# A change to a kernel

A Trainium2 kernel in raw Bass. Each change is traced through the code before it is run; then its result is given, and at the end why.

## The inputs

From the reference program:

~~~python
D_MODEL = 1024
BATCH = 1
SEQ = 1024
DEPTH = 2
Q_BLOCK = 128
NEG_INF = -1e30
MLA_HEADS = 8
MLA_Q_LORA = 256
MLA_KV_LORA = 128
MLA_NOPE_DIM = 64
MLA_ROPE_DIM = 32
MLA_V_DIM = 64
MLA_QK_DIM = MLA_NOPE_DIM + MLA_ROPE_DIM
ROPE_THETA = 10000.0
CONV_CHANNELS = 512
CONV_WIDTH = 31
MIX0_IN = MLA_Q_LORA + MLA_KV_LORA + MLA_ROPE_DIM + 2 * CONV_CHANNELS
MIX0_OUT = MLA_HEADS * MLA_V_DIM + CONV_CHANNELS
NSA_HEADS = 16
NSA_KV_GROUPS = 2
NSA_HEADS_PER_GROUP = NSA_HEADS // NSA_KV_GROUPS
NSA_HEAD_DIM = 64
NSA_KV_WIDTH = NSA_KV_GROUPS * NSA_HEAD_DIM
NSA_IN = NSA_HEADS * NSA_HEAD_DIM + 6 * NSA_KV_WIDTH + 3 * NSA_HEADS
CMP_BLOCK = 32
CMP_STRIDE = 16
CMP_HIDDEN = 128
SLC_BLOCK = 64
SLC_TOP_N = 8
WINDOW = 256
FORCE_SCORE = 1e4
MOE_GROUPS = 4
MOE_EXPERTS_PER_GROUP = 8
MOE_EXPERTS = MOE_GROUPS * MOE_EXPERTS_PER_GROUP
MOE_TOP_K = 2
MOE_HIDDEN = 256
MOE_ROW_BLOCK = 128
kernel_name = "hybrid_mla_conformer_nsa_hmoe"
~~~

The reference program's inputs, by name, type and shape:

~~~text
x: float32 [1, 1024, 1024]
positions: int32 [1, 1024]
norm_mix: float32 [2, 1024]
norm_ffn: float32 [2, 1024]
mix0_w_in: float32 [1, 1024, 1440]
mla_q_a_norm: float32 [1, 256]
mla_w_uq: float32 [1, 256, 768]
mla_kv_a_norm: float32 [1, 128]
mla_w_ukv: float32 [1, 128, 1024]
mla_q_norm: float32 [1, 96]
mla_k_norm: float32 [1, 96]
conv_dw_w: float32 [1, 31, 512]
conv_dw_b: float32 [1, 512]
conv_ln_g: float32 [1, 512]
conv_ln_b: float32 [1, 512]
mix0_w_out: float32 [1, 1024, 1024]
nsa_w_in: float32 [1, 1024, 1840]
nsa_q_norm: float32 [1, 64]
nsa_k_norm_cmp: float32 [1, 64]
nsa_k_norm_slc: float32 [1, 64]
nsa_k_norm_win: float32 [1, 64]
nsa_cmp_pe_k: float32 [1, 32, 64]
nsa_cmp_w1_k: float32 [1, 2048, 128]
nsa_cmp_w2_k: float32 [1, 128, 64]
nsa_cmp_pe_v: float32 [1, 32, 64]
nsa_cmp_w1_v: float32 [1, 2048, 128]
nsa_cmp_w2_v: float32 [1, 128, 64]
nsa_w_out: float32 [1, 1024, 1024]
moe_router_group: float32 [2, 1024, 4]
moe_router_group_b: float32 [2, 4]
moe_router_expert: float32 [2, 1024, 32]
moe_router_expert_b: float32 [2, 32]
moe_w_gate: float32 [2, 32, 1024, 256]
moe_w_up: float32 [2, 32, 1024, 256]
moe_w_down: float32 [2, 32, 256, 1024]
~~~

## The kernel

This version passes the check below. Parts that the changes do not touch are left out, as marked.

~~~python
from contextlib import ExitStack
import numpy as np
import concourse.bass as bass
from concourse import mybir
F32 = mybir.dt.float32
I32 = mybir.dt.int32
U32 = mybir.dt.uint32
ALU = mybir.AluOpType
ACT = mybir.ActivationFunctionType
X_AXIS = mybir.AxisListType.X
P = 128
SEQ = 1024
TILES = SEQ // P
TILE_ORDER = (0, 7, 1, 6, 2, 5, 3, 4)
D = 1024
CHUNKS = D // P
# ... lines 17 to 20 left out
MLA_HEADS = 8
Q_LORA = 256
KV_LORA = 128
NOPE = 64
ROPE = 32
HALF = ROPE // 2
V_DIM = 64
QK = NOPE + ROPE
# ... lines 29 to 43 left out
    def sb(self, name, shape, dt=F32):
        return self.stack.enter_context(self.nc.sbuf_tensor(f"{self.name}_{name}", shape, dt))
    def ps(self, name, shape=(P, BANK)):
        return self.stack.enter_context(self.nc.psum_tensor(f"{self.name}_{name}", list(shape), F32))
    def sem(self, name):
        s = self.stack.enter_context(self.nc.semaphore(f"{self.name}_{name}"))
        Phase.numbers.append(s.num)
        return s
# ... lines 52 to 60 left out
        self.eng, self.sem, self.n = eng, sem, 0
# ... lines 62 to 65 left out
def over(ap, shape):
    return ap.broadcast_to(list(shape))
# ... lines 68 to 85 left out
def first_norm(nc, x_rows, x_here, gain, gain_here, ident, ones, h_cols, scratch, taps_rows, small_rows, pos_rows, small_here,
               taps, small_cols):
    with Phase(nc, "norm0") as ph:
# ... lines 89 to 93 left out
        small_ps = ph.ps("small")
# ... lines 95 to 101 left out
        with nc.Block() as block:
# ... lines 103 to 133 left out
            def _(act):
# ... lines 135 to 142 left out
                def copy_half(t):
                    act.wait_ge(turned, t + 1)
                    act.activation(h_cols[:, 0:4, t * P:(t + 1) * P], bank(t, 0).rearrange("p (c n) -> p c n", c=4),
                                   ACT.Copy).then_inc(copied_act, 1)
# ... lines 147 to 156 left out
            def _(dve):
# ... lines 158 to 162 left out
                def scale(t):
                    dve.wait_ge(x_here[t], 16)
                    dve.wait_ge(rstd_ready, t + 1)
                    if t == 0:
                        dve.wait_ge(gain_here, 16)
                    if t >= 3:
                        dve.wait_ge(turned, t - 2)
                    dve.scalar_tensor_tensor(out=h_rows[:, t % 3, :], in0=x_rows[:, t, :], scalar=rstd[:, t:t + 1],
                                             in1=gain[:, :], op0=ALU.mult, op1=ALU.mult).then_inc(rows_ready, 1)
# ... lines 172 to 212 left out
def mix0_input(nc, h_cols, w_in, w_in_here, latents, lat_sum, conv, gated, taps, bias, pos, sin, cos, scratch, sig, ident, diag):
    HALVES = SEQ // BANK
    WIDTH = TILES * HALF
    with Phase(nc, "mix0in") as ph:
# ... lines 217 to 225 left out
        with nc.Block() as block:
            @block.gpsimd
            def _(pool):
                for j in range(HALF):
                    pool.memset(freq[:, j:j + 1], float(ROPE_THETA ** (-j / HALF))).then_inc(freq_set, 1)
# ... lines 231 to 259 left out
            def _(act):
# ... lines 261 to 265 left out
                def latent(t):
# ... lines 267 to 272 left out
                    act.activation(latents[:, t, :], lat[t % 2][:, 0:LATENT], ACT.Copy).then_inc(lat_copied, 1)
# ... lines 274 to 288 left out
            def _(dve):
                def reduce_angles():
# ... lines 291 to 293 left out
                    dve.wait_ge(freq_set, HALF)
# ... lines 295 to 308 left out
                    dve.engine_nop().then_inc(angles, 1)
# ... lines 310 to 330 left out
def project_out(nc, name, layer, o_cols, w_view, x_rows, early_w, early_here, ident, logits, h_dram, x_kept, A, held, mask_room=None,
# ... lines 332 to 339 left out
    with Phase(nc, name) as ph:
# ... lines 341 to 343 left out
        gain_cols = ph.sb("gain_cols", [P, CHUNKS])
# ... lines 345 to 362 left out
        with nc.Block() as block:
            @block.sync
            def _(sp):
                sp.dma_start(gain_cols[:, :], A["norm_ffn"][layer].rearrange("(p c) -> p c", c=CHUNKS)).then_inc(route_here, 16)
# ... lines 367 to 387 left out
            def _(pool):
                pool.wait_ge(route_here, LOADS)
                for c in range(CHUNKS):
                    pool.tensor_scalar(route_w[:, c, :], route_w[:, c, :], gain_cols[:, c:c + 1], 1.0,
# ... lines 392 to 438 left out
            def _(act):
                def copy_half(t):
# ... lines 441 to 443 left out
                    act.activation(x_cols[:, t % 2, 0:4, :].rearrange("p c n -> p (c n)"), turn[0][:, :],
                                   ACT.Copy).then_inc(copied_act, 1)
# ... lines 446 to 462 left out
            def _(dve):
# ... lines 464 to 478 left out
                def scale(t):
                    dve.wait_ge(rstd_ready, t + 1)
                    if t == 0:
                        dve.wait_ge(gain_here, 16)
                    if t >= 3:
                        dve.wait_ge(stored[t % 3], 16 * (t // 3))
                    dve.scalar_tensor_tensor(out=h_rows[:, t % 3, :], in0=x_rows[:, t, :], scalar=rstd[:, t:t + 1],
                                             in1=gain[:, :], op0=ALU.mult, op1=ALU.mult).then_inc(rows_ready, 1)
# ... lines 487 to 494 left out
                for t in range(TILES):
                    if t + 1 < TILES:
                        add(t + 1, 0)
                    if t:
                        copy_half(t - 1)
                        scale(t - 1)
# ... lines 501 to 509 left out
                        masks.distances(dve, 2 * t + 1)
                    if masks and t == 4:
                        masks.end_distances(dve)
                copy_half(TILES - 1)
                statistic(TILES - 1)
# ... lines 515 to 526 stand in the diff
    diag = tap_diagonals(conv_out_cols)
    with Phase(nc, "mlain") as ph:
        lat_rstd = ph.sb("lat_rstd", [P, 2, TILES])
        lat_cols = ph.sb("lat_cols", [P, 2, 3, P])
        qk = ph.sb("qk", [P, 2, HEADS2, QK])
        sq = ph.sb("sq", [P, 2, HEADS2, QK])
        ssum = ph.sb("ssum", [P, 2, HEADS2])
        rstd = ph.sb("rstd", [P, 2, HEADS2])
# ... lines 535 to 540 left out
        turn = [ph.ps(f"turn{i}") for i in range(2)]
        (folded, own, lat_rstd_ready, lat_ready, lat_turned, lat_copied, up_done, qk_copied, rope_copied, squared, reduced,
         mean_ready, rstd_ready, scaled, qk_ready, turned, out_act, causal_set, tapped, sum_ready, centred, conv_squared,
         conv_own, conv_mean, conv_rooted, conv_scaled, affine, conv_sig) = (ph.sem(n) for n in (
# ... lines 545 to 551 stand in the diff
            return slice(h * BANK, (h + 1) * BANK)
        with nc.Block() as block:
            @block.gpsimd
            def _(pool):
                pool.wait_ge(here, HERE)
# ... lines 557 to 564 stand in the diff
                                     ).then_inc(rope_copied, 1)
                    if t == 1:
                        pool.memset(causal[:, :], 0.0).then_inc(causal_set, 1)
# ... lines 568 to 573 stand in the diff
                    pe.wait_ge(lat_ready, 2 * (t + 1))
                    if t:
                        pe.wait_ge(lat_copied, t)
                    for c in range(3):
                        last = pe.transpose(lat_turn[:, c * P:(c + 1) * P], latents[:, t, c * P:(c + 1) * P], ident[:, :])
                    last.then_inc(lat_turned, 1)
                def up(t):
# ... lines 581 to 583 left out
                    for lo, hi in ((0, BANK), (BANK, UP)):
                        for c in range(2):
                            last = pe.matmul(q_up[:, lo:hi], lat_cols[:, t % 2, c, :], w_uq[:, c, lo:hi], start=(c == 0), stop=(c == 1))
# ... lines 587 to 589 left out
                    for h in range(2):
                        last = pe.matmul(kv_up[:, h * BANK:(h + 1) * BANK], lat_cols[:, t % 2, 2, :],
                                         w_ukv[:, h * BANK:(h + 1) * BANK], start=True, stop=True)
                    last.then_inc(up_done, 1)
                def columns(t):
                    pe.wait_ge(qk_ready, t + 1)
                    for g in range(GROUPS):
                        n = GROUPS * t + g
                        if n >= 2:
                            pe.wait_ge(out_act, n - 1)
                        for j in range(4):
                            last = pe.transpose(turn[n % 2][0:QK, j * P:(j + 1) * P], qk[:, t % 2, 4 * g + j, :], ident[:, :])
                        last.then_inc(turned, 1)
                def conv_sums(source, h):
                    for ct in range(CONV_TILES):
                        last = pe.matmul(conv_ps[:, :], ones[:, :], source[:, ct, part(h)], start=(ct == 0), stop=(ct == LAST))
                    last.then_inc(sum_ready, 1)
                def conv_taps(h, lo, hi):
# ... lines 608 to 611 left out
                    if hi == PE_TAPS:
                        last.then_inc(pe_tapped, 1)
# ... lines 614 to 642 left out
            def head_columns(n):
                t, g = n // GROUPS, n % GROUPS
                to = q_cols if g < GROUPS // 2 else k_cols
                h = 4 * (g % (GROUPS // 2))
                return to[0:QK, h:h + 4, t * P:(t + 1) * P]
            @block.scalar
            def _(act):
                def scale_latent(t):
                    for p, (lo, hi) in enumerate(((0, Q_LORA), (Q_LORA, Q_LORA + KV_LORA))):
                        act.activation(latents[:, t, lo:hi], latents[:, t, lo:hi], ACT.Copy,
                                       scale=lat_rstd[:, p, t:t + 1]).then_inc(lat_ready, 1)
                def copy_latent(t):
# ... lines 655 to 657 left out
                    act.activation(lat_cols[:, t % 2, :, :], lat_turn[:, 0:3 * P].rearrange("p (c n) -> p c n", c=3),
                                   ACT.Copy).then_inc(lat_copied, 1)
                def take(t):
                    act.wait_ge(up_done, 2 * t + 1)
                    if t >= 2:
                        act.wait_ge(turned, GROUPS * (t - 1))
                    act.activation(qk[:, t % 2, 0:MLA_HEADS, :], q_up[:, 0:UP].rearrange("p (h d) -> p h d", d=QK),
                                   ACT.Copy).then_inc(qk_copied, 1)
                    kv = kv_up[:, :].rearrange("p (h d) -> p h d", d=NOPE + V_DIM)
                    act.wait_ge(up_done, 2 * t + 2)
                    act.activation(qk[:, t % 2, MLA_HEADS:, 0:NOPE], kv[:, :, 0:NOPE], ACT.Copy).then_inc(qk_copied, 1)
                    act.activation(v_rows[:, t, :].rearrange("p (h d) -> p h d", d=V_DIM), kv[:, :, NOPE:],
                                   ACT.Copy).then_inc(qk_copied, 1)
                    act.wait_ge(qk_copied, 3 * t + 2)
                    act.wait_ge(rope_copied, t + 1)
                    if t >= 2:
# ... lines 674 to 684 stand in the diff
                        act.wait_ge(qk_ready, t - 1)
                    act.activation(rstd[:, t % 2, :], ssum[:, t % 2, :], ACT.Sqrt).then_inc(rstd_ready, 1)
                def conv_square(h):
                    for ct in range(CONV_TILES):
# ... lines 689 to 693 left out
                def conv_swish():
                    act.wait_ge(sum_ready, 2 * HALVES)
                    for n in range(HALVES * CONV_TILES):
                        h, ct = n // CONV_TILES, n % CONV_TILES
                        act.wait_ge(conv_scaled, n + 1)
                        act.activation(conv[:, ct, part(h)], conv[:, ct, part(h)], ACT.Identity,
                                       bias=ln_b[:, ct:ct + 1], scale=ln_g[:, ct:ct + 1]).then_inc(affine, 1)
# ... lines 701 to 728 left out
            def _(dve):
                def reduce(t):
                    b = t % 2
                    dve.wait_ge(squared, t + 1)
                    if t >= 2:
                        dve.wait_ge(rstd_ready, t - 1)
                    dve.tensor_reduce(ssum[:, b, :], sq[:, b], X_AXIS, ALU.add).then_inc(reduced, 1)
                    dve.wait_ge(reduced, 2 * t + 1)
# ... lines 737 to 764 stand in the diff
                def fold(h, done):
                    to = conv[:, CONV_TILES, part(h)]
                    dve.wait_ge(pe_tapped, h + 1)
                    dve.wait_ge(tapped, done)
# ... lines 769 to 777 left out
                    dve.tensor_scalar(conv_inv[:, part(h)], conv_ps[:, :], 1.0 / CONV, LN_EPS, ALU.mult, ALU.add).then_inc(conv_own, 1)
                    dve.wait_ge(conv_own, h + 1)
                    dve.reciprocal(conv_inv[:, part(h)], conv_inv[:, part(h)]).then_inc(conv_mean, 1)
                def conv_scale(h):
# ... lines 782 to 787 stand in the diff
                dve.reciprocal(lat_sum[:, :, :], lat_sum[:, :, :]).then_inc(own, 1)
                j = 0
                for j in range(TAPS_FIRST):
                    tap(j)
                fold(0, TAPS_FIRST)
                j = TAPS_FIRST
                dve.wait_ge(here, HERE)
                for t in range(TILES):
                    reduce(t)
                    if t < 4:
                        for _ in range(TAPS_BETWEEN[t][0]):
                            tap(j)
                            j += 1
                    if t == 4:
# ... lines 802 to 808 stand in the diff
                            j += 1
                    if t == 3:
                        fold(1, DVE_TAPS + 1)
                        conv_sum(dve, LAST, conv, tapped, DVE_TAPS + FOLDS)
# ... lines 813 to 820 left out
def attend(nc, name, steps, ident, loads=None, prepare=None, room=None):
    S = len(steps)
    BR = len(steps[0]["branches"])
# ... lines 824 to 830 left out
    groups = [[(r, lo, min(lo + 2, br["blocks"])) for r, br in enumerate(st["branches"])
               for lo in range(0, br["blocks"], 2)] for st in steps]
    PT_BUFS = max(len(g) for g in groups)
    first = np.cumsum([0] + [len(g) for g in groups]).tolist()
    flat = [(s, *g) for s, gs in enumerate(groups) for g in gs]
    by_act = [n % 4 != 2 for n in range(len(flat))]
    act_count = np.cumsum(by_act).tolist()
    dve_count = [n + 1 - c for n, c in enumerate(act_count)]
    def wide(s):
        return BR > 1 and steps[s]["branches"][0]["blocks"] * P > BANK
    with Phase(nc, name) as ph:
# ... lines 842 to 852 left out
        (scored, masked, bias_ready, exp_done, inv_ready, scaled, turned, copied_act, copied_dve, valued, added) = (
            ph.sem(n) for n in ("scored", "masked", "bias", "exp", "inv", "scaled", "turned", "copied_act",
                                "copied_dve", "valued", "added"))
        prepared = ph.sem("prepared")
        def part(s, r, h):
            return probs[:, s % BUFS, h, AT[r]:AT[r] + steps[s]["branches"][r]["blocks"] * P]
        def scores_of(s, r, h):
            return s_ps[h][:, r * BANK:r * BANK + steps[s]["branches"][r]["blocks"] * P]
# ... lines 861 to 867 left out
        with nc.Block() as block:
# ... lines 869 to 873 left out
            def _(pe):
# ... lines 875 to 879 left out
                def score(s, r):
                    st, br = steps[s], steps[s]["branches"][r]
# ... lines 882 to 891 left out
                def turn(n):
                    s, r, lo, hi = flat[n]
                    pe.wait_ge(scaled, SUB * s + 2 * (r + 1))
# ... lines 895 to 901 left out
                def value(n):
                    s, r, lo, hi = flat[n]
                    br = steps[s]["branches"][r]
# ... lines 905 to 932 left out
            def _(act):
                def exps(s, r, h):
# ... lines 935 to 937 left out
                    act.activation(part(s, r, h), part(s, r, h), ACT.Exp, bias=bias[:, b, i:i + 1], scale=steps[s]["scale"][h],
                                   accum_out=total[:, b, i:i + 1]).then_inc(exp_done, 1)
                def copy(to, source):
                    return act.activation(to, source, ACT.Copy)
# ... lines 942 to 956 left out
            def _(pool):
                for s in range(S):
                    for i in range(SUB):
# ... lines 960 to 963 left out
                        pool.tensor_scalar(part(s, r, h), part(s, r, h), inv[:, s % BUFS, i:i + 1],
                                           1.0 if gate is None else gate[h], ALU.mult, ALU.mult).then_inc(scaled, 1)
            @block.vector
            def _(dve):
# ... lines 968 to 977 left out
                def biased(s, r):
                    dve.wait_ge(masked, SUB * s + 2 * (r + 1))
                    b, at = s % BUFS, slice(2 * r, 2 * r + 2)
                    if steps[s]["minus"] is None:
                        dve.tensor_scalar(bias[:, b, at], top[:, b, at], -steps[s]["scale"][0], None, ALU.mult).then_inc(bias_ready, 1)
                    else:
                        dve.tensor_tensor(bias[:, b, at], top[:, b, at], steps[s]["minus"], ALU.mult).then_inc(bias_ready, 1)
# ... lines 985 to 1029 left out
def mla_attention(nc, q_cols, k_cols, v_rows, causal, o_cols, ident, rows_to_clear, loads):
    with Phase(nc, "mla") as ph:
        cleared = ph.sem("cleared")
        def clear_rows(sp, masked):
            for rows in rows_to_clear:
                for h in range(D // BANK):
                    sp.dma_start(rows[:, h * BANK:(h + 1) * BANK], causal[:, 0:BANK]).then_inc(cleared, 16)
            loads(sp, masked)
            sp.wait_ge(cleared, 16 * len(rows_to_clear) * (D // BANK))
        scale = QK ** -0.5
        steps = []
# ... lines 1041 to 1050 left out
GROUPS = 4
# ... lines 1052 to 1115 left out
def load_expert(eng, A, layer, e, w, here, down_free=None):
    gate, up, down = (A[n][layer] for n in ("moe_w_gate", "moe_w_up", "moe_w_down"))
    eng.dma_start(w[:, GATE, :], gate[bass.ds(e, 1)].rearrange("o (p c) f -> p (o c f)", p=P)).then_inc(here, 16)
    eng.dma_start(w[:, UP, :], up[bass.ds(e, 1)].rearrange("o (p c) f -> p (o c f)", p=P)).then_inc(here, 16)
    if down_free:
        eng.wait_ge(*down_free)
    eng.dma_start(w[:, DOWN, :].rearrange("p (c n) -> p c n", c=2), down[bass.ds(e, 1)].rearrange("o (c p) n -> p (o c) n", p=P)).then_inc(here, 16)
def load_place(eng, A, layer, i, order, w, w_here, down_free=None):
# ... lines 1124 to 1126 left out
def load_router(nc, layer, w, bias, here, A):
    with nc.allow_non_contiguous_dma(reason="small weights, once"):
        nc.sync.dma_start(w[:, :, 0:GROUPS], A["moe_router_group"][layer].rearrange("(p c) n -> p c n", p=P)).then_inc(here, 16)
        nc.sync.dma_start(w[:, :, GROUPS:], A["moe_router_expert"][layer].rearrange("(p c) n -> p c n", p=P)).then_inc(here, 16)
    nc.sync.dma_start(bias[:, 0:GROUPS], A["moe_router_group_b"][layer].partition_broadcast(P)).then_inc(here, 16)
    nc.sync.dma_start(bias[:, GROUPS:], A["moe_router_expert_b"][layer].partition_broadcast(P)).then_inc(here, 16)
# ... lines 1133 to 1135 left out
def route_and_experts(nc, name, layer, logits, w, w_here, ident, ones, index, order, order_ready, more, gates, extra_end, turn_no,
# ... lines 1137 to 1143 left out
    with Phase(nc, name) as ph:
        T, G4, E8 = TILES, GROUPS, PER_GROUP
        STEPS = SEQ // P
# ... lines 1147 to 1166 left out
        steps = ph.sb("steps", [P, STEPS])
# ... lines 1168 to 1175 left out
        inner = ph.sb("inner", [P, T, E8])
# ... lines 1177 to 1250 left out
        with nc.Block() as block:
# ... lines 1252 to 1350 left out
            def _(pe):
# ... lines 1352 to 1435 left out
                pe.matmul(total_ps[:, 0:EXPERTS], ones[:, :], so_far[:, :, T - 1], start=True, stop=True).then_inc(ranked, 1)
# ... lines 1437 to 1476 left out
            def _(act):
# ... lines 1478 to 1484 left out
                def weigh_y(n, b, gate):
                    act.wait_ge(down_done, n + (LEAD + 1))
                    act.activation(y[:, b, 0:BANK], y_ps[0][:, :], ACT.Copy, scale=gate).then_inc(y_act, 1)
# ... lines 1488 to 1516 left out
            def _(dve):
# ... lines 1518 to 1565 left out
                dve.tensor_tensor(parts[:, :, :], group, over(group_top[:, :].unsqueeze(2), (P, T, G4)),
                                  ALU.subtract).then_inc(exps_ready, 1)
# ... lines 1568 to 1575 left out
                dve.tensor_tensor(ratio[:, :], inner_top[:, 1, :], inner_top[:, 0, :], ALU.subtract).then_inc(exps_ready, 1)
# ... lines 1577 to 1710 left out
def second_norm(nc, x_rows, used, y_sent, gain_cols, gain_here, ident, h_cols, w_in, w_cmp_here,
                cmp_pair, pe_rows, pe_pair, pe_here, x_view, loads):
    HALF_TILES = TILES // 2
    with Phase(nc, "next") as ph:
# ... lines 1715 to 1730 left out
        with nc.Block() as block:
# ... lines 1732 to 1777 left out
            def _(act):
# ... lines 1779 to 1783 left out
                def scale(t):
                    act.wait_ge(mean_ready, t + 1)
                    act.activation(rstd[:, t:t + 1], mean[:, t:t + 1], ACT.Sqrt).then_inc(rstd_ready, 1)
                    act.wait_ge(rstd_ready, t + 1)
                    if t >= 2:
                        act.wait_ge(turned, t - 1)
                    act.activation(h_rows[:, t % 2, :], x_rows[:, t, :], ACT.Copy, scale=rstd[:, t:t + 1]).then_inc(rows_ready, 1)
# ... lines 1791 to 1825 left out
def moe(nc, layer, logits, more, ident, ones, h_dram, x_kept, y, spare_w, arena, held, pool_sems, A, load_next=None):
# ... lines 1827 to 1868 left out
SLOPES = [float(np.float32(2.0 ** (-8.0 * (h + 1) / NSA_HEADS))) for h in range(NSA_HEADS)]
# ... lines 1870 to 1882 left out
def nsa_inputs(nc, h_cols, w_in, w_q_here, w_kv_here, q_cols, k_cols, v_rows, cmp_pair, pe_pair, w1, w2, cmp_gain, cmp_here, k_cmp_pair,
# ... lines 1884 to 1889 left out
    with Phase(nc, "nsain") as ph:
# ... lines 1891 to 1902 left out
        both = KV_GROUPS * N_CMP
# ... lines 1904 to 1913 left out
        (gain_ready, cmp_done, cmp_copied, projected, copied, squared, reduced, own, rstd_ready, scaled,
         rows_ready, turned, out_act, out_dve) = (ph.sem(n) for n in (
             "gain", "cmp", "cmp_copied", "projected", "copied", "squared", "reduced", "own", "rstd",
             "scaled", "rows_ready", "turned", "out_act", "out_dve"))
        with nc.Block() as block:
# ... lines 1919 to 1924 left out
            def _(pe):
# ... lines 1926 to 1952 left out
                def columns(t):
                    pe.wait_ge(rows_ready, 3 * t + 1)
                    for g in range(GR):
# ... lines 1956 to 1958 left out
                        if n >= 3:
                            pe.wait_ge(out_dve if g == 1 else out_act, t if g == 1 else 2 * (t - 1) + (1 if g == 0 else 2))
# ... lines 1961 to 2004 left out
            def _(act):
# ... lines 2006 to 2009 left out
                def take_queries(t):
# ... lines 2011 to 2014 left out
                    act.activation(rows[:, b, 0:NSA_HEADS, :].rearrange("p h d -> p (h d)"), q_ps[:, :], ACT.Copy).then_inc(copied, 1)
                    act.wait_ge(copied, 4 * t + 1)
                    take_squares(t, 0)
                def take_keys_and_gates(t):
# ... lines 2019 to 2021 left out
                    act.activation(rows[:, b, NSA_HEADS:, :].rearrange("p (r h) d -> p r (h d)", r=2), kv[:, :, 0, :],
                                   ACT.Copy).then_inc(copied, 1)
                    act.activation(v_rows[:, t, :, :], kv[:, :, 1, :], ACT.Copy).then_inc(copied, 1)
# ... lines 2025 to 2027 left out
                    act.activation(gates[:, :, :, t].rearrange("p h r -> p r h"),
                                   gate_ps[:, 0:NSA_IN - GATES].rearrange("p (r h) -> p r h", r=BRANCHES),
                                   ACT.Copy).then_inc(copied, 1)
                def root(t, part):
                    act.wait_ge(own, 4 * t + 2 * (part + 1))
                    if t >= 2:
                        act.wait_ge(scaled, 2 * (t - 2) + part + 1)
                    act.activation(rstd[:, t % 2, PARTS[part]], total[:, PARTS[part]], ACT.Sqrt).then_inc(rstd_ready, 1)
                def columns(t):
                    for g in (0, 2):
                        act.wait_ge(turned, GR * t + g + 1)
                        act.activation(column_place(t, g), turn[g][:, :].rearrange("p (h n) -> p h n", h=4),
                                       ACT.Copy).then_inc(out_act, 1)
                def compress_sigmoid():
                    act.wait_ge(cubic_ready, 1)
                    act.activation(cube, cube, ACT.Sigmoid, scale=float(2 * np.sqrt(2 / np.pi))).then_inc(sig_ready, 1)
# ... lines 2044 to 2059 left out
            def _(dve):
                mine = Own(dve, own)
                def scale_gain():
                    dve.wait_ge(head_gain_here, 16 * 3)
                    for h in range(NSA_HEADS):
                        dve.tensor_scalar(gain[:, h, :], head_gain[:, 0, :], HD ** -0.5 / SLOPES[h], None, ALU.mult).then_inc(gain_ready, 1)
                def normalise(t, part):
# ... lines 2067 to 2076 left out
                    dve.tensor_tensor(rows[:, b, heads], rows[:, b, heads], over(rstd[:, b, heads].unsqueeze(2), (P, n, HD)),
                                      ALU.mult).then_inc(scaled, 1)
                    dve.wait_ge(scaled, 2 * t + part + 1)
                def columns(t):
                    b = t % 2
                    normalise(t, 0)
                    if t == 0:
                        dve.wait_ge(gain_ready, NSA_HEADS)
# ... lines 2085 to 2142 left out
def load_positions(eng, pe_rows, here, A):
    for k, kind in enumerate(("k", "v")):
        view = A[f"nsa_cmp_pe_{kind}"][0].rearrange("(h l) d -> l h d", h=2)
        for copy in range(2):
            eng.dma_start(pe_rows[:, k, :, copy * HD:(copy + 1) * HD], view).then_inc(here, 16)
COMPRESSION_LOADS = 7
def load_compression(eng, w1, w2, gain, here, A):
    for k, kind in enumerate(("k", "v")):
        w_view = A[f"nsa_cmp_w1_{kind}"][0].rearrange("(l d) n -> d l n", d=HD)
        for half in range(2):
            rows, ls = slice(half * HD, (half + 1) * HD), slice(half * CMP_HALF, (half + 1) * CMP_HALF)
            eng.dma_start(w1[rows, k], w_view[:, ls]).then_inc(here, 16)
        eng.dma_start(w2[:, k, :], A[f"nsa_cmp_w2_{kind}"][0]).then_inc(here, 16)
    eng.dma_start(gain[:, :], A["nsa_k_norm_cmp"][0].partition_broadcast(N_CMP)).then_inc(here, 16)
WINDOW_WIDTH = TILES * WIN_BLOCKS * P
SMALL_WIDTH = TILES * N_CMP + N_CMP + 2 * TILES * N_SLC
# ... lines 2159 to 2166 left out
class Masks:
    def __init__(self, ph, room, side, dram, A, stored):
        at = 0
        self.all, self.dram, self.A = room, dram, A
        self.near, at = room[:, 0:CAUSAL_WIDTH], CAUSAL_WIDTH
        self.window, at = room[:, at:at + WINDOW_WIDTH].rearrange("p (t n) -> p t n", t=TILES), at + WINDOW_WIDTH
# ... lines 2173 to 2175 left out
        at = SLOPE_WIDTH + SMALL_WIDTH
# ... lines 2177 to 2196 left out
    def distances(self, dve, t):
        at, width = causal_at(t), (t + 1) * P
        ends = slice(CMP_BLOCK - 1, SEQ, CMP_STRIDE)
        dve.tensor_scalar(self.near[:, at:at + width], self.key[:, 0:width], self.query[:, t:t + 1], None,
                          ALU.subtract).then_inc(self.dist, 1)
        dve.tensor_scalar(self.near_cmp[:, t, :], self.key[:, ends][:, 0:N_CMP], self.query[:, t:t + 1], None,
                          ALU.subtract).then_inc(self.dist, 1)
        first = max(t + 1 - WIN_BLOCKS, 0) * P
        dve.tensor_scalar(self.window[:, t, 0:width - first], self.key[:, first:width], self.query[:, t:t + 1], None,
                          ALU.subtract).then_inc(self.dist, 1)
# ... lines 2207 to 2212 left out
    def hide(self, pool):
# ... lines 2214 to 2226 left out
        pool.engine_nop().then_inc(self.fixed_set, 1)
# ... lines 2228 to 2236 left out
        pool.engine_nop().then_inc(self.pool_done, 1)
CHOSEN_EARLY = {5: (7, 3), 6: (6, 4)}
def leave_out(dve, g, t, near, chosen, left_out):
    at, n = causal_at(t), (t + 1) * P // SLC_BLOCK
# ... lines 2241 to 2244 left out
def compressed(nc, q_cols, k_cmp_pair, v_cmp_pair, near_cmp, seen_cmp, fixed, free, slopes, small_here, near_here, gates, near, chosen,
# ... lines 2246 to 2250 left out
    with Phase(nc, "cmpatt") as ph:
# ... lines 2252 to 2270 left out
        with nc.Block() as block:
# ... lines 2272 to 2325 left out
            def _(act):
# ... lines 2327 to 2334 left out
                def outputs(i):
                    for half in range(2):
                        act.wait_ge(valued, 2 * i + half + 1)
                        act.activation(o_all[:, i * SEQ + half * BANK:i * SEQ + (half + 1) * BANK], o_ps[half][:, :],
                                       ACT.Copy).then_inc(out_ready, 1)
# ... lines 2340 to 2342 left out
                for i in range(PAIRS):
# ... lines 2344 to 2347 left out
                    for half in range(2):
# ... lines 2349 to 2351 left out
                        act.activation(p_cols[:, i % 2, half * BANK:(half + 1) * BANK], t_ps[half][:, :], ACT.Copy).then_inc(copied, 1)
# ... lines 2353 to 2424 left out
def nsa_attention(nc, q_cols, k_cols, v_rows, near, chosen, left_out, window, slopes, gates, o_all, ident, loads, room):
    PER_GROUP_PAIRS = PAIRS // KV_GROUPS
    early = [t for ts in CHOSEN_EARLY.values() for t in ts]
    due = {i: (0, t) for i, t in enumerate(TILE_ORDER) if t not in early}
    spread = (PER_GROUP_PAIRS - 1) * TILES // TILES
    due.update({TILES + spread * i: (1, t) for i, t in enumerate(TILE_ORDER)})
# ... lines 2431 to 2439 left out
    steps = []
    for pair in range(PAIRS):
        g = pair * KV_GROUPS // PAIRS
        mine = slice(g * HD, (g + 1) * HD)
        for t in TILE_ORDER:
            start = max(t + 1 - WIN_BLOCKS, 0)
            at = causal_at(t)
            steps.append(dict(
                q=[q_cols[rows, pair * SEQ + t * P:pair * SEQ + (t + 1) * P] for rows in halves],
                scale=(SLOPES[2 * pair], SLOPES[2 * pair + 1]), minus=slopes[:, 2 * pair:2 * pair + 2, 1],
# ... lines 2450 to 2460 left out
    attend(nc, "nsaatt", steps, ident, loads, choose_blocks, room)
def nsa_w_in(arena):
    return arena[:, :].rearrange("p (c n) -> p c n", c=CHUNKS)
def load_nsa_w_in(sp, A, arena, w_in_here):
    w_in = nsa_w_in(arena)
    view = A["nsa_w_in"][0].rearrange("(p c) n -> p c n", c=CHUNKS)
    for (lo, hi), here in zip(((KC, KS), (0, KC), (KS, NSA_IN)), w_in_here):
        sp.dma_start(w_in[:, :, lo:hi], view[:, :, lo:hi]).then_inc(here, 16)
def layer1(nc, A, arena, w_in_here, x_rows, used, y_sent, gates, logits, ident, h_dram, x_before, x_kept, mask_dram, held):
# ... lines 2470 to 2472 left out
    with Phase(nc, "layer1") as ph:
# ... lines 2474 to 2484 left out
        with Phase(nc, "l1b") as first:
# ... lines 2486 to 2489 left out
            gain_cols = first.sb("gain_cols", [P, CHUNKS])
# ... lines 2491 to 2497 left out
            nc.sync.dma_start(gain_cols[:, :], A["norm_mix"][1].rearrange("(p c) -> p c", c=CHUNKS)).then_inc(gain_here, 16)
            load_positions(nc.sync, pe_rows, pe_here, A)
            def loads(sp):
                with nc.allow_non_contiguous_dma(reason="small, once"):
                    load_compression(sp, w1, w2, cmp_gain, cmp_here, A)
            for i, norm in enumerate(("nsa_q_norm", "nsa_k_norm_slc", "nsa_k_norm_win")):
                nc.sync.dma_start(head_gain[:, i, :], A[norm][0].partition_broadcast(P)).then_inc(head_gain_here, 16)
            second_norm(nc, x_rows, used, y_sent, gain_cols, gain_here, ident, h_cols, w_in, w_cmp_here,
# ... lines 2506 to 2508 left out
        with Phase(nc, "l1c") as mid:
# ... lines 2510 to 2516 left out
            with Phase(nc, "l1d") as inner:
                small = inner.sb("small", [P, SMALL_WIDTH])
                near_cmp, seen_cmp, fixed, free = small_masks(small)
                at = CAUSAL_WIDTH + WINDOW_WIDTH
                nc.sync.dma_start(small[:, :], mask_dram[:, at + SLOPE_WIDTH:]).then_inc(small_here, 16)
# ... lines 2522 to 2541 left out
def layer0(nc, A, x_rows, logits, ident, ones, rows_to_clear, h_dram, x_kept, mask_dram, held):
    q_cols = x_rows
    x_view = A["x"].rearrange("b (t p) d -> p (b t) d", p=P)
    with Phase(nc, "layer0") as ph:
        o_cols = ph.sb("o_cols", [P, CHUNKS * SEQ])
        o_view = o_cols[:, :].rearrange("p (c n) -> p c n", c=CHUNKS)
        k_cols = ph.sb("k_cols", [P, MLA_HEADS, SEQ])
        v_rows = ph.sb("v_rows", [P, TILES, MLA_HEADS * V_DIM])
        causal = ph.sb("causal", [P, SEQ])
        latents = o_cols[:, 0:TILES * LATENT].rearrange("p (t n) -> p t n", t=TILES)
        conv_cols = o_view[:, MLA_HEADS * V_DIM // P:, :]
        h_cols = k_cols
        v_flat = v_rows[:, :, :].rearrange("p t n -> p (t n)")
        with Phase(nc, "l0a") as inner:
            conv = inner.sb("conv", [P, CONV_TILES + 1, SEQ])
            gated_last = inner.sb("gated_last", [P, PAD + SEQ])
            gated = [v_flat[:, ct * (PAD + SEQ):(ct + 1) * (PAD + SEQ)] for ct in range(FIRST_TILES)] + [gated_last]
# ... lines 2559 to 2564 stand in the diff
                (0, TILES), (TILES, CONV_TILES), (TILES + CONV_TILES, CONV_TILES), (TILES + 2 * CONV_TILES, CONV_TILES),
                (TILES + 3 * CONV_TILES, LATENT // P)))
            taps_rows = causal[0:TAPS, 0:CONV]
            small_rows = causal[0:SMALL_ROWS, CONV:CONV + P]
            pos_rows = causal[0:TILES, CONV + P:CONV + 2 * P].bitcast(I32)
            lat_sum = inner.sb("lat_sum", [P, 2, TILES])
            sin = inner.sb("sin", [P, TILES, HALF])
            cos = inner.sb("cos", [P, TILES, HALF])
            small_here, mla_here = inner.sem("small_here"), inner.sem("mla_here")
            with Phase(nc, "l0b") as early:
                w_in = early.sb("w_in", [P, CHUNKS, MIX0_IN])
                gain = early.sb("gain", [P, D])
                w_here, gain_here = early.sem("w_here"), early.sem("gain_here")
                x_here = [early.sem(f"x_here{t}") for t in range(TILES)]
                sp = nc.sync
# ... lines 2580 to 2585 stand in the diff
                           small_here, taps, small_cols)
# ... lines 2587 to 2593 stand in the diff
        nc.sync.dma_start(out_w[:, :, :], w_view[:, :, 0:BANK]).then_inc(out_w_here, 16)
        def loads(sp, masked):
            per_pair = 2 * TILES
            for pair in range(MLA_HEADS // 2):
# ... lines 2598 to 2600 left out
        mla_attention(nc, q_cols, k_cols, v_rows, causal, o_cols, ident, rows_to_clear, loads)
# ... lines 2602 to 2604 left out
def trunk(nc, A, out):
# ... lines 2606 to 2610 left out
    with Phase(nc, "trunk") as ph:
        x_rows = ph.sb("x_rows", [P, TILES, D])
        ident = ph.sb("ident", [P, P])
        ones = ph.sb("ones", [P, P])
# ... lines 2615 to 2622 left out
        ahead = [nc.alloc_sbuf_tensor_at(f"ahead{i}", [P, 3, CHUNKS * HIDDEN], F32, offset=at)[:, :, :] for i, at in enumerate(places)]
        held = [Held(nc, 0, list(ahead))]
        layer0(nc, A, x_rows, logits, ident, ones, [h_dram[SEQ:, :]], h_dram, x_kept[0], mask_dram, held[0])
        arena = ph.sb("arena", [P, CHUNKS * NSA_IN])
        w_in_here = [nc.alloc_semaphore(f"w_in_here{n}") for n in range(3)]
        used = moe(nc, 0, logits, more, ident, ones, h_dram, x_kept[0], y, spare_w, arena, held[0], pool_sems[0], A,
# ... lines 2629 to 2634 left out
        used = moe(nc, 1, logits, more, ident, ones, h_dram, x_kept[1], y, spare_w, arena, held[1], pool_sems[1], A)
        end_results(nc, used, pool_sems[1]["y"][0])
NAMES = ["x", "positions", "norm_mix", "norm_ffn", "mix0_w_in", "mla_q_a_norm", "mla_w_uq", "mla_kv_a_norm",
         "mla_w_ukv", "mla_q_norm", "mla_k_norm", "conv_dw_w", "conv_dw_b", "conv_ln_g", "conv_ln_b", "mix0_w_out",
# ... lines 2639 to 2655 left out
~~~

## The check

Each version is built for the chip and then run in the instruction-level simulator with its race detector on. The run must end, and the outputs must be finite and agree with the reference within bounds. A version can fail by a data race, a semaphore race, a deadlock, NaN or inf, wrong values, a read of memory that it has not written, or a refusal by the build. The simulator fills memory that was never written with NaN and refuses most reads of bytes that still belong to an earlier tile.

## Change 1, to the kernel above

~~~diff
--- before.py
+++ after.py
@@ -515,12 +515,12 @@
                 scale(TILES - 1)
                 take_logits(TILES - 1)
 def mla_inputs(nc, latents, lat_sum, q_cols, k_cols, v_rows, conv, gated, taps, conv_bias, conv_out_cols, ln_g, ln_b,
-               w_uq, w_ukv, lat_gain, qk_gain, here, sin, cos, causal, ident, ones):
+               w_uq, w_ukv, lat_gain, qk_gain, gain_cols, here, sin, cos, causal, ident, ones):
     HEADS2 = 2 * MLA_HEADS
     UP = MLA_HEADS * QK
     HALVES = SEQ // BANK
     LAST = CONV_TILES - 1
-    HERE = 16 * 4
+    HERE = 16 * 6
     TAPS_FIRST = 8
     TAPS_BETWEEN = ((2, 1), (2, 1), (2, 1), (1, 1))
     FOLDS = HALVES
@@ -545,7 +545,7 @@
              "folded", "own", "lat_rstd", "lat_ready", "lat_turned", "lat_copied", "up", "qk_copied", "rope", "squared",
              "reduced", "mean", "rstd", "scaled", "qk_ready", "turned", "out_act", "causal_set", "tapped", "sums",
              "centred", "conv_squared", "conv_own", "conv_mean", "conv_rooted", "conv_scaled", "affine", "conv_sig"))
-        pe_tapped = ph.sem("pe_tapped")
+        pe_tapped, rotated, gain_ready = ph.sem("pe_tapped"), ph.sem("rotated"), ph.sem("gain_ready")
         GROUPS = HEADS2 // 4
         square = conv_out_cols
         def part(h):
@@ -557,8 +557,23 @@
                 for c in range(2):
                     pool.tensor_scalar(w_uq[:, c, :], w_uq[:, c, :], lat_gain[:, c:c + 1], 1.0, ALU.mult, ALU.mult).then_inc(folded, 1)
                 pool.tensor_scalar(w_ukv[:, :], w_ukv[:, :], lat_gain[:, 2:3], 1.0, ALU.mult, ALU.mult).then_inc(folded, 1)
+                def rotate(t):
+                    b = t % 2
+                    x1, x2 = qk[:, b, :, NOPE:NOPE + HALF], qk[:, b, :, NOPE + HALF:]
+                    rot = sq[:, b].rearrange("p h d -> p (h d)")[:, 0:4 * HEADS2 * HALF].rearrange(
+                        "p (n h d) -> p n h d", n=4, h=HEADS2)
+                    c, s = (over(m[:, t:t + 1, :], (P, HEADS2, HALF)) for m in (cos, sin))
+                    pool.wait_ge(scaled, 3 * (t + 1))
+                    for n, (x, m) in enumerate(((x1, c), (x2, s), (x1, s), (x2, c))):
+                        pool.tensor_tensor(rot[:, n], x, m, ALU.mult).then_inc(rotated, 1)
+                    pool.wait_ge(rotated, 6 * t + 4)
+                    pool.tensor_tensor(x1, rot[:, 0], rot[:, 1], ALU.subtract).then_inc(rotated, 1)
+                    pool.tensor_tensor(x2, rot[:, 2], rot[:, 3], ALU.add).then_inc(rotated, 1)
+                    pool.wait_ge(rotated, 6 * (t + 1))
+                    pool.engine_nop().then_inc(qk_ready, 1)
                 for t in range(TILES):
                     if t >= 2:
+                        rotate(t - 2)
                         pool.wait_ge(turned, GROUPS * (t - 1))
                     pool.tensor_copy(qk[:, t % 2, MLA_HEADS:, NOPE:],
                                      over(latents[:, t:t + 1, Q_LORA + KV_LORA:], (P, MLA_HEADS, ROPE))
@@ -568,6 +583,8 @@
                         pool.wait_ge(causal_set, 1)
                         pool.affine_select(out=causal[:, SEQ - P:], in_=causal[:, SEQ - P:], compare_op=ALU.is_ge, fill=-BIG,
                                            base=0, pattern=[[-1, P]], channel_multiplier=1)
+                rotate(TILES - 2)
+                rotate(TILES - 1)
             @block.tensor
             def _(pe):
                 def turn_latent(t):
@@ -674,11 +691,15 @@
                         act.wait_ge(qk_ready, t - 1)
                     act.activation(sq[:, t % 2], qk[:, t % 2], ACT.Square).then_inc(squared, 1)
                 def columns(t):
+                    if t == 0:
+                        act.wait_ge(here, HERE)
+                        act.wait_ge(gain_ready, 1)
                     for g in range(GROUPS):
                         n = GROUPS * t + g
+                        side = g // (GROUPS // 2)
                         act.wait_ge(turned, n + 1)
                         act.activation(head_columns(n), turn[n % 2][0:QK, :].rearrange("p (h n) -> p h n", h=4),
-                                       ACT.Copy).then_inc(out_act, 1)
+                                       ACT.Copy, scale=gain_cols[0:QK, side:side + 1]).then_inc(out_act, 1)
                 def root(t):
                     act.wait_ge(mean_ready, t + 1)
                     if t >= 2:
@@ -737,28 +758,15 @@
                     dve.tensor_scalar(ssum[:, b, :], ssum[:, b, :], 1.0 / QK, RMS_EPS, ALU.mult, ALU.add).then_inc(reduced, 1)
                     dve.wait_ge(reduced, 2 * t + 2)
                     dve.reciprocal(ssum[:, b, :], ssum[:, b, :]).then_inc(mean_ready, 1)
-                def rotate(t):
+                def scale(t):
                     b = t % 2
-                    steps = 9 * t
                     dve.wait_ge(rstd_ready, t + 1)
                     rows = qk[:, b]
                     dve.tensor_tensor(rows, rows, over(rstd[:, b, :].unsqueeze(2), (P, HEADS2, QK)), ALU.mult).then_inc(scaled, 1)
-                    dve.wait_ge(scaled, steps + 1)
+                    dve.wait_ge(scaled, 3 * t + 1)
                     for side in range(2):
-                        half = qk[:, b, side * MLA_HEADS:(side + 1) * MLA_HEADS, :]
-                        dve.tensor_tensor(half, half, over(qk_gain[:, side:side + 1, :], (P, MLA_HEADS, QK)), ALU.mult).then_inc(scaled, 1)
-                    dve.wait_ge(scaled, steps + 3)
-                    x1, x2 = qk[:, b, :, NOPE:NOPE + HALF], qk[:, b, :, NOPE + HALF:]
-                    rot = sq[:, b].rearrange("p h d -> p (h d)")[:, 0:4 * HEADS2 * HALF].rearrange(
-                        "p (n h d) -> p n h d", n=4, h=HEADS2)
-                    c, s = (over(m[:, t:t + 1, :], (P, HEADS2, HALF)) for m in (cos, sin))
-                    for n, (x, m) in enumerate(((x1, c), (x2, s), (x1, s), (x2, c))):
-                        dve.tensor_tensor(rot[:, n], x, m, ALU.mult).then_inc(scaled, 1)
-                    dve.wait_ge(scaled, steps + 7)
-                    dve.tensor_tensor(x1, rot[:, 0], rot[:, 1], ALU.subtract).then_inc(scaled, 1)
-                    dve.tensor_tensor(x2, rot[:, 2], rot[:, 3], ALU.add).then_inc(scaled, 1)
-                    dve.wait_ge(scaled, steps + 9)
-                    dve.engine_nop().then_inc(qk_ready, 1)
+                        rope = qk[:, b, side * MLA_HEADS:(side + 1) * MLA_HEADS, NOPE:]
+                        dve.tensor_tensor(rope, rope, over(qk_gain[:, side:side + 1, NOPE:], (P, MLA_HEADS, ROPE)), ALU.mult).then_inc(scaled, 1)
                 def tap(j):
                     folds = 1 if j >= TAPS_FIRST else 0
                     conv_tap(dve, j, LAST, gated, taps, conv_bias, conv, tapped, j + folds)
@@ -782,6 +790,7 @@
                     dve.wait_ge(conv_rooted, h + 1)
                     for ct in range(CONV_TILES):
                         dve.tensor_tensor(conv[:, ct, part(h)], conv[:, ct, part(h)], conv_rstd[:, part(h)], ALU.mult).then_inc(conv_scaled, 1)
+                dve.memset(gain_cols[NOPE:QK, :], 1.0).then_inc(gain_ready, 1)
                 dve.tensor_scalar(lat_sum[:, 0, :], lat_sum[:, 0, :], 1.0 / Q_LORA, RMS_EPS, ALU.mult, ALU.add).then_inc(own, 1)
                 dve.tensor_scalar(lat_sum[:, 1, :], lat_sum[:, 1, :], 1.0 / KV_LORA, RMS_EPS, ALU.mult, ALU.add).then_inc(own, 1)
                 dve.wait_ge(own, 2)
@@ -802,7 +811,7 @@
                         centre(0)
                     if t in (5, 6):
                         conv_variance(t - 5)
-                    rotate(t)
+                    scale(t)
                     if t < 4:
                         for _ in range(TAPS_BETWEEN[t][1]):
                             tap(j)
@@ -2559,6 +2568,7 @@
             w_uq = inner.sb("w_uq", [P, 2, MLA_HEADS * QK])
             w_ukv = inner.sb("w_ukv", [P, MLA_HEADS * (NOPE + V_DIM)])
             qk_gain = inner.sb("qk_gain", [P, 2, QK])
+            gain_cols = inner.sb("gain_cols", [P, 2])
             taps = inner.sb("taps", [P, CONV_TILES, TAPS])
             small_cols = inner.sb("small_cols", [P, SMALL_ROWS])
             pos, conv_bias, ln_g, ln_b, lat_gain = (small_cols[:, lo:lo + n] for lo, n in (
@@ -2580,6 +2590,10 @@
                 load_first(sp, A, x_view, x_rows, x_here, gain, gain_here, taps_rows, small_rows, pos_rows, small_here, w_in, w_here)
                 sp.dma_start(qk_gain[:, 0, :], A["mla_q_norm"][0].partition_broadcast(P)).then_inc(mla_here, 16)
                 sp.dma_start(qk_gain[:, 1, :], A["mla_k_norm"][0].partition_broadcast(P)).then_inc(mla_here, 16)
+                with nc.allow_non_contiguous_dma(reason="small, once"):
+                    for side, norm in enumerate(("mla_q_norm", "mla_k_norm")):
+                        sp.dma_start(gain_cols[0:NOPE, side:side + 1],
+                                     A[norm][0][0:NOPE].rearrange("(d o) -> d o", o=1)).then_inc(mla_here, 16)
                 sp.dma_start(w_uq[:, :, :], A["mla_w_uq"][0].rearrange("(c p) n -> p c n", p=P)).then_inc(mla_here, 16)
                 sp.dma_start(w_ukv[:, :], A["mla_w_ukv"][0]).then_inc(mla_here, 16)
                 first_norm(nc, x_rows, x_here, gain, gain_here, ident, ones, h_cols, conv, taps_rows, small_rows, pos_rows,
@@ -2587,7 +2601,7 @@
                 mix0_input(nc, h_cols, w_in, w_here, latents, lat_sum, conv, gated, taps, conv_bias, pos,
                            sin, cos, causal, gain[:, :].rearrange("p (b n) -> p b n", b=2), ident, tap_diagonals(conv_cols))
             mla_inputs(nc, latents, lat_sum, q_cols, k_cols, v_rows, conv, gated, taps, conv_bias, conv_cols, ln_g, ln_b,
-                       w_uq, w_ukv, lat_gain, qk_gain, mla_here, sin, cos, causal, ident, ones)
+                       w_uq, w_ukv, lat_gain, qk_gain, gain_cols, mla_here, sin, cos, causal, ident, ones)
         out_w = ph.sb("out_w", [P, CHUNKS, BANK])
         out_w_here, x_back = ph.sem("out_w_here"), ph.sem("x_back")
         w_view = A["mix0_w_out"][0].rearrange("(c p) n -> p c n", p=P)
~~~

### Trace

1. Hunks in order.
- Signature and `HERE`: `gain_cols` is added, and `HERE` goes from 64 to 96.
- Semaphores: `rotated` and `gain_ready` are new.
- Pool: `rotate(t)` appears, called as `rotate(t - 2)` in the loop and twice after it; it touches `qk`, `sq`, `cos`, `sin`, `scaled`, `rotated`, `qk_ready`.
- ACT `columns`: waits at t = 0, and a per-partition `scale=gain_cols[0:QK, side:side + 1]`.
- DVE: `rotate` becomes `scale`, with 3 increments of `scaled` per tile where there were 9, and gain only on columns 64 to 95.
- DVE: a memset of `gain_cols[NOPE:QK, :]`, and the call renamed.
- layer0: `gain_cols` [128, 2], two small DMAs on `mla_here`, and the call's argument.

2. Does `mla_here` reach 96? The printed DMAs on it are `qk_gain` twice, `gain_cols` twice, `w_uq` and `w_ukv`: 6 × 16 = 96. Every printed wait asks for the full `HERE`, so partial counts from several DMAs in flight cannot satisfy one early. This matches the Trainium skill's DMA page, where only the full sum says that all data has landed.

3. Who writes `gain_cols[0:96, 0:2]` before ACT reads it? Partitions 0 to 63 come from the DMAs, columns 0 and 1, from `A[norm][0][0:NOPE]` viewed as [64, 1]. Partitions 64 to 95 come from the memset. ACT at t = 0 does `act.wait_ge(here, HERE)` and `act.wait_ge(gain_ready, 1)`. Partitions 96 to 127 stay unwritten, and the slice `0:QK` stops at 96. The two writers have disjoint partitions, so they need no order. The memset starts at partition 64, a quadrant start, with 32 rows of fp32.

4. Is the ACT operand legal? Input `turn[n % 2][0:QK, :]` is PSUM fp32, the output has 96 partitions, and the scale is a [96, 1] SBUF pointer. The ScalarE page lists per-partition scales as an ordinary operand, and `scale_latent` uses the same form with Copy.

5. Is the arithmetic the same? Columns after the transpose have dimension d on partition d, so partitions 0 to 63 are the nope part and take the gain there; 64 to 95 take 1.0. The rope part takes its gain in `scale` before rotation, as formerly. `side = g // (GROUPS // 2)` with the local GROUPS = 16 // 4 = 4 gives 0, 0, 1, 1. `head_columns` sends g = 0, 1 to `q_cols` and 2, 3 to `k_cols`, so the sides agree. The nope part never entered the rotation, so moving its gain past it is exact but for rounding.

6. `scaled` counts. t = 0: the full multiply makes 1, DVE waits for 1, and the two halves make 2 and 3. t = 1: 4, wait 4, then 5, 6. t = 7: 22, wait 22, then 23, 24. Pool waits 3, 6, …, 24. Can `scale(t + 1)` push the count before the halves of t have finished? All increments come from DVE, whose queue is strict FIFO in the PSUM page's words; the wait for 3t+1 also gates the halves, and pool's threshold 3t+3 is the third increment in that queue order. The next multiply is also behind `rstd_ready` and the reduction's own waits. The early case does not arise.

7. `rotated` counts. For t = 0 four products make 4, pool waits 4, subtract and add make 6, wait 6, then the nop raises `qk_ready` to 1. For t = 7: base 42, wait 46, wait 48. The GPSIMD page warns that consecutive Pool instructions are no barrier between cores; here each dependent pair has its wait. The four products read `x1`, `x2` and write separate `rot[:, n]`; the overwrites come after wait 6t+4. `rot` takes 4·16·16 = 1024 of the 1536 elements in `sq[:, b]`.

8. Are `sq` and `qk` ordered across engines now?
- `rot` overwrites `sq[:, b]`, which DVE `reduce(t)` read. DVE waits for `reduced` before the reciprocal, ACT roots, and `scale(t)` waits `rstd_ready`; pool then waits `scaled`. Ordered.
- ACT's Square of tile t rewrites `sq[:, t % 2]` after `act.wait_ge(qk_ready, t - 1)`, meaning rotation t - 2 is complete: at t = 2 it waits 1, at t = 7 it waits 6.
- ACT `root(t)` rewrites `rstd[:, t % 2]` after the same count, and that count implies `scale(t - 2)` had read it.
- PE reads `qk` after `pe.wait_ge(qk_ready, t + 1)`, behind `rotated` 6(t+1), which is behind all three `scaled`.
- Pool copies the key rope of tile t after `turned` 4(t - 1), and `take(t)` also waits for that count.

No pair is left open. The removed DVE waits `steps + 7` and `steps + 9` went with the instructions they guarded.

9. Are the pool operands legal? `qk`, `sq`, `cos`, `sin` are SBUF; no PSUM is touched. `x1` is (128, 16, 16), and the tables broadcast (128, 1, 16) to that. `cos` and `sin` are filled in the earlier `mix0_input` phase; the ordering there rests on the end of its Block, whose lines are not printed.

10. Can the pool queue deadlock? Pool order: copy(0), copy(1), rotate(0), wait turned 4, copy(2), rotate(1), wait turned 8, copy(3), …, rotate(6), rotate(7). rotate(0) needs `scaled` 3, from tile 0's copy, squares and root, none needing later pool work. Then columns(0) on PE gives `turned` 4 and copy(2) runs. The new edge is that rotate(t) now stands behind copy(t + 1), which needs `turned` 4t, that is columns(t - 1); PE runs columns in tile order anyway.

11. Does that edge close a ring through ACT? Square(t) waits rotate(t - 2), which needs columns(t - 3), whose last group needs ACT's outputs of tile t - 3. Formerly `take(t)` already waited `rope_copied` t+1, hence `turned` 4(t - 1), hence ACT's outputs of tile t - 2, an even later tile. So the hidden ACT order must already place them earlier. For t = 7: the old demand is columns(5), the new one columns(4). DVE's `reduce(t + 1)` no longer trails the rotation and waits on other engines only by `squared` and `rstd_ready`. The first-trip wait on `gain_ready` is met by a memset at the head of DVE's stream, with no wait before it. No ring is found. The ACT and PE main loops are left out.

12. Space. Printed layer0, l0a and l0b buffers with the trunk's large ones come to about 203 KiB, and some allocations are left out, so the total cannot be formed. The addition is 8 bytes per partition, plus any padding. Names: the prefix of `inner` keeps `gain_cols` apart from the l1b one.

13. Weighing. No fault survives. The riskiest new access is pool writing `rot` into `sq` while ACT will write the next squares there; `act.wait_ge(qk_ready, t - 1)` together with `pool.wait_ge(rotated, 6 * (t + 1))` closes it. Remaining doubt lies in the hidden ACT/PE loops and in the unsummed space. The forecast is that the version will pass.

Verdict before the run: it passes the check (chance of passing: 88 in 100).

### Result

The version passed the check. It also gave the right result on a Trainium2 chip.

## Why change 1 passed

A near version failed with a data race:

~~~text
RaceCondition: Serialization hazard (Pool instruction with Q7 core 4 writing SBUF partitions 64-79 then Pool instruction with Q7 core 0 writing SBUF partitions 64-79): the earlier instruction is Pool instruction #28 and engine Pool is only synchronized with Pool instructions through #24 when the current instruction issues; two Q7 cores both reading, or both writing, the same 16 SBUF partitions at the same time can corrupt data and hang the Pool engine (seen on trn2 hardware). Make the Pool engine wait for the earlier instruction's completion before it issues the current one.
Earlier instruction:
[cut]
~~~

From that version to this one:

~~~diff
--- before.py
+++ after.py
@@ -558,5 +558,4 @@
                     pool.tensor_scalar(w_uq[:, c, :], w_uq[:, c, :], lat_gain[:, c:c + 1], 1.0, ALU.mult, ALU.mult).then_inc(folded, 1)
                 pool.tensor_scalar(w_ukv[:, :], w_ukv[:, :], lat_gain[:, 2:3], 1.0, ALU.mult, ALU.mult).then_inc(folded, 1)
-                pool.memset(gain_cols[NOPE:QK, :], 1.0).then_inc(gain_ready, 1)
                 def rotate(t):
                     b = t % 2
@@ -792,4 +791,5 @@
                     for ct in range(CONV_TILES):
                         dve.tensor_tensor(conv[:, ct, part(h)], conv[:, ct, part(h)], conv_rstd[:, part(h)], ALU.mult).then_inc(conv_scaled, 1)
+                dve.memset(gain_cols[NOPE:QK, :], 1.0).then_inc(gain_ready, 1)
                 dve.tensor_scalar(lat_sum[:, 0, :], lat_sum[:, 0, :], 1.0 / Q_LORA, RMS_EPS, ALU.mult, ALU.add).then_inc(own, 1)
                 dve.tensor_scalar(lat_sum[:, 1, :], lat_sum[:, 1, :], 1.0 / KV_LORA, RMS_EPS, ALU.mult, ALU.add).then_inc(own, 1)
~~~

The place where it could most easily have broken is the fill of partitions 64 to 95 of `gain_cols`. In a Pool compute instruction the Q7 cores are counted from the operand's start partition (a settled fact), so a memset starting at partition 64 puts core 0 on 64-79. A Pool instruction starting at partition 0 puts core 4 there. The message states the rule: two Q7 cores both writing, or both reading, the same 16 partitions at once can corrupt data and hang Pool, unless Pool waits for the earlier instruction's completion.

The near version had `pool.memset(gain_cols[NOPE:QK, :], 1.0).then_inc(gain_ready, 1)` directly after `pool.tensor_scalar(w_ukv[:, :], ...)`, a write over all partitions from 0, with no Pool wait between. The message's pair, core 4 then core 0 writing 64-79, fits these two; the earlier instruction is likely the `w_ukv` fold, or a `w_uq` fold before it, since its text is cut. The buffers differ; the clash is over partitions, not bytes.

In this version `dve.memset(gain_cols[NOPE:QK, :], 1.0).then_inc(gain_ready, 1)` does the fill on VectorE, so no core takes part. The printed Pool instructions that remain use full-height operands starting at partition 0. ACT's read is ordered by `act.wait_ge(gain_ready, 1)`.

The trace in hindsight. The forecast was right. Steps 3 and 4 cover the deciding bytes: memset and DMAs fill rows 0 to 95, and ACT waits for both. Step 3 noted the start at partition 64 but not why the engine matters, and step 7 treated cores only for dependent pairs; the shared-partition hazard of unaligned Pool operands was never raised, so the riskiest place named in step 13 is not the near version's. Recounted: `HERE` 6 × 16 = 96, `scaled` 3 per tile up to 24, `rotated` 42, 46, 48, `rot` 1024 of 1536; all hold. Steps 9, 11 and 12 rested on left-out lines (Block end, ACT and PE loops, space); the result settles those for the simulator, and the reported chip run gave right values.

To carry over. When a Pool compute instruction with an operand starting at a partition other than 0 is added beside full-height Pool instructions, count its Q7 cores from that start and check that Pool waits for the earlier instruction's completion, even where the buffers differ; a fill on VectorE involves no Q7 core.
